# Forget-gate bias of the second layer's causal attention folded into the score matmul through extra contraction rows, with slot and buffer counts retuned

A Trainium2 kernel in Tile, reviewed for correctness before it was run.

## The reference

~~~python
import math
import jax
import jax.numpy as jnp
from jax import lax
import numpy as np
D_MODEL = 1024
BATCH = 1
SEQ = 256
DEPTH = 2
HEAD_DIM = 64
MIX_WIDTH = D_MODEL
N_HEADS_A = (MIX_WIDTH // 2) // (2 * HEAD_DIM)
DV_A = 2 * HEAD_DIM
N_HEADS_B = (MIX_WIDTH // 2) // HEAD_DIM
DILATED_PATTERNS = ((128, 1), (512, 4), (2048, 16))
N_HEADS_C = (MIX_WIDTH // 2) // HEAD_DIM
MOBA_BLOCK = 256
MOBA_TOPK = 3
MOBA_Q_CHUNK = 16
N_HEADS_D = (MIX_WIDTH // 2) // HEAD_DIM
FORGET_BIAS_INIT = 4.0
Q_BLOCK = 128
NUM_BUCKETS = 32
MAX_DISTANCE = 128
N_BIAS_HEADS = max(N_HEADS_A + N_HEADS_B, N_HEADS_C)
D_FF = -(-8 * D_MODEL // (3 * 256)) * 256
LN_EPS = 1e-5
DEEPNORM_ALPHA = (2 * DEPTH) ** 0.25
DEEPNORM_BETA = (8 * DEPTH) ** -0.25
ATTN_SCALE = HEAD_DIM ** -0.5
AB_SIZES = [N_HEADS_A * 2 * HEAD_DIM, N_HEADS_A * 2 * HEAD_DIM, N_HEADS_A * DV_A,
            N_HEADS_B * HEAD_DIM, N_HEADS_B * HEAD_DIM, N_HEADS_B * HEAD_DIM]
CD_SIZES = [N_HEADS_C * HEAD_DIM] * 3 + [N_HEADS_D * HEAD_DIM] * 3 + [N_HEADS_D]
AB_SPLITS = [int(s) for s in np.cumsum(AB_SIZES)[:-1]]
CD_SPLITS = [int(s) for s in np.cumsum(CD_SIZES)[:-1]]
IN_AB = sum(AB_SIZES)
IN_CD = sum(CD_SIZES)
kernel_name = "hybrid_diff_dilated_moba_fox_block"
f32 = jnp.float32
def t5_bucket(dist):
    n = jnp.maximum(dist, 0)
    max_exact = NUM_BUCKETS // 2
    nf = jnp.maximum(n, 1).astype(f32)
    large = max_exact + (jnp.log(nf / max_exact) / math.log(MAX_DISTANCE / max_exact)
                         * (NUM_BUCKETS - max_exact)).astype(jnp.int32)
    large = jnp.minimum(large, NUM_BUCKETS - 1)
    return jnp.where(n < max_exact, n, large)
def t5_bias(table_cols, dist):
    return jnp.moveaxis(table_cols[t5_bucket(dist)], -1, 0).astype(f32)
def layer_norm(x, g, b):
    xf = x.astype(f32)
    mu = xf.mean(-1, keepdims=True)
    var = jnp.square(xf - mu).mean(-1, keepdims=True)
    return ((xf - mu) * lax.rsqrt(var + LN_EPS) * g + b).astype(x.dtype)
def causal_block_attention(q, k, v, map_w, bias_fn):
    B, H, M, T, _ = q.shape
    k_pos = jnp.arange(T)
    def block(q0):
        qb = lax.dynamic_slice_in_dim(q, q0, Q_BLOCK, axis=3)
        q_pos = q0 + jnp.arange(Q_BLOCK)
        s = jnp.einsum('bhmqd,bhmkd->bhmqk', qb, k).astype(f32) + bias_fn(q_pos)
        s = jnp.where(k_pos[None, :] <= q_pos[:, None], s, -jnp.inf)
        p = jnp.einsum('bhmqk,m->bhqk', jax.nn.softmax(s, axis=-1), map_w)
        return jnp.einsum('bhqk,bhkd->bhqd', p.astype(v.dtype), v)
    out = lax.map(block, jnp.arange(T // Q_BLOCK) * Q_BLOCK)
    return jnp.moveaxis(out, 0, 2).reshape(B, H, T, v.shape[-1])
def dilated_attention(q, k, v, table_cols):
    B, H, T, dh = q.shape
    outs, lses = [], []
    for window, dil in DILATED_PATTERNS:
        W = window // dil
        L = T // dil
        nb = -(-L // W)
        pad = nb * W - L
        def strided(a):
            a = a.reshape(B, H, L, dil, a.shape[-1]).swapaxes(2, 3)
            return jnp.pad(a, ((0, 0), (0, 0), (0, 0), (0, pad), (0, 0)))
        def with_prev(a):
            ab = a.reshape(B, H, dil, nb, W, a.shape[-1])
            prev = jnp.pad(ab, ((0, 0), (0, 0), (0, 0), (1, 0), (0, 0), (0, 0)))[:, :, :, :-1]
            return jnp.concatenate([prev, ab], axis=4)
        qb = strided(q).reshape(B, H, dil, nb, W, dh)
        kb = with_prev(strided(k))
        vb = with_prev(strided(v))
        u_q = jnp.arange(nb)[:, None] * W + jnp.arange(W)[None, :]
        u_k = jnp.arange(nb)[:, None] * W + jnp.arange(-W, W)[None, :]
        du = u_q[:, :, None] - u_k[:, None, :]
        valid = (du >= 0) & (du <= W) & (u_k[:, None, :] >= 0)
        bias = t5_bias(table_cols, du * dil)
        s = jnp.einsum('bhrnqd,bhrnkd->bhrnqk', qb, kb).astype(f32) + bias[None, :, None]
        s = jnp.where(valid, s, -jnp.inf)
        m = s.max(-1, keepdims=True)
        p = jnp.exp(s - m)
        den = p.sum(-1)
        o = jnp.einsum('bhrnqk,bhrnkd->bhrnqd', p.astype(vb.dtype), vb) / den[..., None]
        o = o.reshape(B, H, dil, nb * W, dh)[:, :, :, :L].swapaxes(2, 3).reshape(B, H, T, dh)
        lse = (m[..., 0] + jnp.log(den)).reshape(B, H, dil, nb * W)[..., :L]
        outs.append(o)
        lses.append(lse.swapaxes(2, 3).reshape(B, H, T))
    w = jax.nn.softmax(jnp.stack(lses), axis=0)
    return jnp.sum(w[..., None] * jnp.stack(outs), axis=0).astype(q.dtype)
def moba_attention(q, k, v, table_cols):
    B, H, T, dh = q.shape
    n_blk = -(-T // MOBA_BLOCK)
    pad = n_blk * MOBA_BLOCK - T
    kp = jnp.pad(k, ((0, 0), (0, 0), (0, pad), (0, 0)))
    vp = jnp.pad(v, ((0, 0), (0, 0), (0, pad), (0, 0)))
    k_blk = kp.reshape(B, H, n_blk, MOBA_BLOCK, dh)
    v_blk = vp.reshape(B, H, n_blk, MOBA_BLOCK, dh)
    k_mean = k_blk.mean(axis=3)
    top = min(MOBA_TOPK, n_blk)
    b_idx = jnp.arange(B)[:, None, None, None]
    h_idx = jnp.arange(H)[None, :, None, None]
    bias_flat = table_cols.T.reshape(-1).astype(f32)
    in_blk = jnp.arange(MOBA_BLOCK)
    def chunk(q0):
        qc = lax.dynamic_slice_in_dim(q, q0, MOBA_Q_CHUNK, axis=2)
        q_pos = q0 + jnp.arange(MOBA_Q_CHUNK)
        own = q0 // MOBA_BLOCK
        gate = jnp.einsum('bhcd,bhnd->bhcn', qc, k_mean).astype(f32)
        gate = jnp.where(jnp.arange(n_blk) < own, gate, -jnp.inf)
        top_s, top_i = lax.top_k(gate, top)
        sel_ok = jnp.isfinite(top_s)
        k_sel = k_blk[b_idx, h_idx, top_i]
        v_sel = v_blk[b_idx, h_idx, top_i]
        sel_pos = top_i[..., None] * MOBA_BLOCK + in_blk
        sel_bucket = t5_bucket(q_pos[:, None, None] - sel_pos)
        s_sel = (jnp.einsum('bhcd,bhcnkd->bhcnk', qc, k_sel).astype(f32)
                 + bias_flat[h_idx[..., None] * NUM_BUCKETS + sel_bucket])
        s_sel = jnp.where(sel_ok[..., None], s_sel, -jnp.inf)
        own_start = own * MOBA_BLOCK
        k_own = lax.dynamic_slice_in_dim(kp, own_start, MOBA_BLOCK, axis=2)
        v_own = lax.dynamic_slice_in_dim(vp, own_start, MOBA_BLOCK, axis=2)
        own_dist = q_pos[:, None] - (own_start + in_blk)[None, :]
        s_own = (jnp.einsum('bhcd,bhkd->bhck', qc, k_own).astype(f32)
                 + t5_bias(table_cols, own_dist)[None])
        s_own = jnp.where(own_dist >= 0, s_own, -jnp.inf)
        s = jnp.concatenate([s_sel.reshape(B, H, MOBA_Q_CHUNK, top * MOBA_BLOCK), s_own], axis=-1)
        p = jax.nn.softmax(s, axis=-1).astype(v.dtype)
        p_sel = p[..., :top * MOBA_BLOCK].reshape(B, H, MOBA_Q_CHUNK, top, MOBA_BLOCK)
        p_own = p[..., top * MOBA_BLOCK:]
        return (jnp.einsum('bhcnk,bhcnkd->bhcd', p_sel, v_sel)
                + jnp.einsum('bhck,bhkd->bhcd', p_own, v_own))
    out = lax.map(chunk, jnp.arange(T // MOBA_Q_CHUNK) * MOBA_Q_CHUNK)
    return jnp.moveaxis(out, 0, 2).reshape(B, H, T, dh)
def split_heads(a, dh):
    B, T, _ = a.shape
    return a.reshape(B, T, -1, dh).transpose(0, 2, 1, 3)
def merge_heads(a):
    B, H, T, dh = a.shape
    return a.transpose(0, 2, 1, 3).reshape(B, T, H * dh)
def mixer_ab(h, w_in, w_o, lam, subln_g, table, lambda_init):
    B, T, _ = h.shape
    qa, ka, va, qb, kb, vb = jnp.split(h @ w_in, AB_SPLITS, axis=-1)
    qa = qa.reshape(B, T, N_HEADS_A, 2, HEAD_DIM).transpose(0, 2, 3, 1, 4) * ATTN_SCALE
    ka = ka.reshape(B, T, N_HEADS_A, 2, HEAD_DIM).transpose(0, 2, 3, 1, 4)
    va = split_heads(va, DV_A)
    lamf = lam.astype(f32)
    lam_full = (jnp.exp(jnp.sum(lamf[0] * lamf[1])) - jnp.exp(jnp.sum(lamf[2] * lamf[3]))
                + lambda_init)
    map_w = jnp.stack([jnp.ones((), f32), -lam_full])
    table_a = table[:, :N_HEADS_A]
    k_pos = jnp.arange(T)
    bias_a = lambda q_pos: t5_bias(table_a, q_pos[:, None] - k_pos[None, :])[None, :, None]
    oa = causal_block_attention(qa, ka, va, map_w, bias_a).astype(f32)
    oa = oa * lax.rsqrt(jnp.mean(jnp.square(oa), -1, keepdims=True) + LN_EPS)
    oa = (oa * subln_g * (1.0 - lambda_init)).astype(h.dtype)
    ob = dilated_attention(split_heads(qb, HEAD_DIM) * ATTN_SCALE, split_heads(kb, HEAD_DIM),
                           split_heads(vb, HEAD_DIM), table[:, N_HEADS_A:N_HEADS_A + N_HEADS_B])
    return jnp.concatenate([merge_heads(oa), merge_heads(ob)], axis=-1) @ w_o
def mixer_cd(h, w_in, w_o, forget_b, table):
    qc, kc, vc, qd, kd, vd, fd = jnp.split(h @ w_in, CD_SPLITS, axis=-1)
    oc = moba_attention(split_heads(qc, HEAD_DIM) * ATTN_SCALE, split_heads(kc, HEAD_DIM),
                        split_heads(vc, HEAD_DIM), table[:, :N_HEADS_C])
    log_f = jax.nn.log_sigmoid((fd + forget_b).astype(f32)).transpose(0, 2, 1)
    cum = jnp.cumsum(log_f, axis=-1)
    fox_bias = lambda q_pos: (cum[:, :, q_pos, None] - cum[:, :, None, :])[:, :, None]
    od = causal_block_attention((split_heads(qd, HEAD_DIM) * ATTN_SCALE)[:, :, None],
                                split_heads(kd, HEAD_DIM)[:, :, None],
                                split_heads(vd, HEAD_DIM), jnp.ones((1,), f32), fox_bias)
    return jnp.concatenate([merge_heads(oc), merge_heads(od)], axis=-1) @ w_o
def swiglu(h, w_in, w_out):
    g, u = jnp.split(h @ w_in, 2, axis=-1)
    return (jax.nn.silu(g) * u) @ w_out
def setup_inputs(seed: int = 0) -> dict:
    key = jax.random.key(seed)
    ks = jax.random.split(key, 15)
    n_even = (DEPTH + 1) // 2
    n_odd = DEPTH // 2
    nrm = lambda k, shape, std: jax.random.normal(k, shape, f32) * std
    return {
        "x": nrm(ks[0], (BATCH, SEQ, D_MODEL), 1.0),
        "c": nrm(ks[1], (BATCH, D_MODEL), 1.0),
        "rel_bias": nrm(ks[2], (NUM_BUCKETS, N_BIAS_HEADS), 0.5),
        "w_ada": nrm(ks[3], (DEPTH, D_MODEL, 6 * D_MODEL), 0.1 * D_MODEL ** -0.5),
        "b_ada": nrm(ks[4], (DEPTH, 6 * D_MODEL), 0.01),
        "ln_g": 1.0 + nrm(ks[5], (DEPTH, 2, D_MODEL), 0.01),
        "ln_b": nrm(ks[6], (DEPTH, 2, D_MODEL), 0.01),
        "w_in_ab": nrm(ks[7], (n_even, D_MODEL, IN_AB), D_MODEL ** -0.5),
        "diff_lambda": nrm(ks[8], (n_even, 4, HEAD_DIM), 0.1),
        "diff_subln_g": 1.0 + nrm(ks[9], (n_even, DV_A), 0.01),
        "w_in_cd": nrm(ks[10], (n_odd, D_MODEL, IN_CD), D_MODEL ** -0.5),
        "forget_b": FORGET_BIAS_INIT + nrm(ks[11], (n_odd, N_HEADS_D), 0.5),
        "w_o": nrm(ks[12], (DEPTH, MIX_WIDTH, D_MODEL), DEEPNORM_BETA * MIX_WIDTH ** -0.5),
        "w_ffn_in": nrm(ks[13], (DEPTH, D_MODEL, 2 * D_FF), D_MODEL ** -0.5),
        "w_ffn_out": nrm(ks[14], (DEPTH, D_FF, D_MODEL), DEEPNORM_BETA * D_FF ** -0.5),
    }
def reference(x, c, rel_bias, w_ada, b_ada, ln_g, ln_b, w_in_ab, diff_lambda, diff_subln_g,
              w_in_cd, forget_b, w_o, w_ffn_in, w_ffn_out):
    for l in range(DEPTH):
        ada = jax.nn.silu(c) @ w_ada[l] + b_ada[l]
        sh1, sc1, g1, sh2, sc2, g2 = [a[:, None, :] for a in jnp.split(ada, 6, axis=-1)]
        h = x * (1.0 + sc1) + sh1
        if l % 2 == 0:
            i = l // 2
            lambda_init = 0.8 - 0.6 * math.exp(-0.3 * l)
            y = mixer_ab(h, w_in_ab[i], w_o[l], diff_lambda[i], diff_subln_g[i], rel_bias,
                         lambda_init)
        else:
            i = l // 2
            y = mixer_cd(h, w_in_cd[i], w_o[l], forget_b[i], rel_bias)
        x = layer_norm(DEEPNORM_ALPHA * x + (1.0 + g1) * y, ln_g[l, 0], ln_b[l, 0])
        h = x * (1.0 + sc2) + sh2
        y = swiglu(h, w_ffn_in[l], w_ffn_out[l])
        x = layer_norm(DEEPNORM_ALPHA * x + (1.0 + g2) * y, ln_g[l, 1], ln_b[l, 1])
    return x
_drawn_inputs = setup_inputs
def setup_inputs(seed=0):
    import zlib
    import numpy as np
    out = dict(_drawn_inputs(seed))
    spreads = {}
    factors = {'b_ada': 4.064, 'ln_g': 2.671, 'ln_b': 2.732, 'diff_subln_g': 28.063, 'forget_b': 32.632}
    for name, (base, spread) in spreads.items():
        noise = np.random.default_rng([zlib.crc32(name.encode()), seed]).standard_normal(out[name].shape)
        drawn = base * np.exp(spread * noise) if base else spread * noise
        out[name] = jnp.asarray(drawn.astype(out[name].dtype))
    for name, factor in factors.items():
        out[name] = (out[name] * factor).astype(out[name].dtype)
    return out
~~~

## The kernel before

This version passed the check below.

Parts that the change does not touch are left out, as marked.

~~~python
import math
from contextlib import ExitStack
import concourse.bass as bass
import concourse.tile as tile
from concourse import mybir
from concourse._compat import with_exitstack
from concourse.masks import make_identity
F32 = mybir.dt.float32
F32R = mybir.dt.float32r
I32 = mybir.dt.int32
AF = mybir.ActivationFunctionType
OP = mybir.AluOpType
D = 1024
T = 256
DEPTH = 2
DFF = 2816
NU = DFF // 256
KT = 8
NB = 32
EPS = 1e-5
ALPHA = (2 * DEPTH) ** 0.25
LAMBDA_INIT = 0.2
BIG = 1e30
NV = 384
MAGIC = float(0x5F3759DF - (1 << 22) - (1 << 31))
NS = 14
NW = 15
NR = 10
LOW = 200
DEFER = 8
BANK_Y = ((3, 5), (4, 6))
@with_exitstack
def trunk(ctx, tc, x, c, rel_bias, w_ada, b_ada, ln_g, ln_b, w_in_ab, diff_lambda,
          diff_subln_g, w_in_cd, forget_b, w_o, w_ffn_in, w_ffn_out, k_bucket, k_tri, out):
    nc = tc.nc
    V, A, G, PE = nc.vector, nc.scalar, nc.gpsimd, nc.tensor
    ctx.enter_context(tc.manual_schedule(engines={mybir.EngineType.SP}))
    const = ctx.enter_context(tc.tile_pool(name="const", bufs=1))
    slots = ctx.enter_context(tc.tile_pool(name="slots", bufs=NS))
    weights = ctx.enter_context(tc.tile_pool(name="weights", bufs=NW))
    hs = ctx.enter_context(tc.tile_pool(name="hs", bufs=4))
    raws = ctx.enter_context(tc.tile_pool(name="raws", bufs=NR))
    work = ctx.enter_context(tc.tile_pool(name="work", bufs=2))
    small = ctx.enter_context(tc.tile_pool(name="small", bufs=4))
    psum = ctx.enter_context(tc.tile_pool(name="psum", bufs=1, space=bass.MemoryType.PSUM))
    dram = ctx.enter_context(tc.tile_pool(name="dram", bufs=1, space=bass.MemoryType.DRAM))
    def bank(i, name):
        return psum.tile([128, 512], F32, tag=f"b{i}", name=name)
    def s4(shape, name, dt=F32):
        return slots.tile(shape, dt, tag="s4", name=name)
# ... lines 51 to 54 left out
    room = {"ring": 0}
    at = {"dma": 0, "done": 0, "made": 0, "used": 0}
    def split(hi, lo, src):
        A.copy(hi, src)
        V.tensor_tensor(lo, src, hi.bitcast(F32), OP.subtract)
    def load_ahead():
        while at["dma"] < len(stream) and at["dma"] - at["done"] < NR:
            e = stream[at["dma"]]
            if "load" in e:
                e["load"]()
                at["dma"] += 1
                continue
            e["raw"] = raws.tile([128, 1024], F32, tag="raw", name=f"raw{at['dma']}")
            if "before" in e:
                e["before"]()
            for dst, src in e["dmas"](e["raw"]):
                nc.sync.dma_start(dst, src)
            at["dma"] += 1
    def next_piece():
        if at["dma"] == at["done"]:
            load_ahead()
        e = stream[at["done"]]
        if "load" not in e:
            with tc.high_priority(offset=-LOW if room["ring"] else 0):
                if "key" in e:
# ... lines 80 to 82 left out
                    else:
                        hi, lo = (weights.tile([128, 1024], F32R, tag="w", name=f"{p}{n}")
                                  for p in ("hi", "lo"))
                        at["made"] += 1
                    split(hi, lo, e["raw"])
                    pieces[e["key"]] = (hi, lo)
                else:
                    e["work"](e["raw"])
        at["done"] += 1
        load_ahead()
    def pump():
        while at["done"] < len(stream):
            key = stream[at["done"]].get("key")
            if key and key not in spare and at["made"] - at["used"] >= room["ring"]:
# ... lines 97 to 121 left out
    c_raw = const.tile([128, KT], F32, name="c_raw")
    A.dma_start(c_raw, c.rearrange("o (p j) -> p (o j)", p=128))
    ident = const.tile([128, 128], F32, name="ident")
    make_identity(nc, ident)
    ones = const.tile([128, 128], F32, name="ones")
    V.memset(ones, 1.0)
    mhalf = const.tile([128, 1], F32, name="mhalf")
    G.memset(mhalf, -0.5)
    c_sb = const.tile([128, KT], F32, name="c_sb")
    A.activation(c_sb[:, 0:1], ones[:, 0:1], AF.Silu)
    A.activation(c_sb, c_raw, AF.Silu)
    tab = const.tile([33, 12], F32, name="tab")
    G.memset(tab[32:33, :], 1.0)
    kmask = const.tile([128, T], F32, name="kmask")
# ... lines 136 to 138 left out
    xt = [const.tile([128, 1024], F32, name=f"x{t}") for t in range(2)]
# ... lines 140 to 145 left out
    subln = const.tile([128, 1], F32, name="subln")
    fb = const.tile([8, 1], F32, name="fb")
    tri = const.tile([128, 128], F32, name="tri")
    lams = const.tile([128, 2], F32, name="lams")
    nlam = const.tile([128, 1], F32, name="nlam")
# ... lines 151 to 171 left out
    bcol = const.tile([128, 96], F32, name="bcol")
    lncol = const.tile([128, 64], F32, name="lncol")
# ... lines 174 to 207 left out
    def column(ps, n, l, i, k0, name):
        col = ada.get((l, i))
        if col is None:
            col = ada[l, i] = const.tile([128, KT], F32, name=f"col{l}{i}")
        b0 = l * 48 + i * 8 + k0
        V.scalar_tensor_tensor(col[:, k0:k0 + n], ps, 1.0 if i in (1, 4) else 0.0,
                               bcol[:, b0:b0 + n], OP.add, OP.add)
    def flush(b, *want, rest=True):
        while any((l, i) not in ada and all(f[:2] != (l, i) for f in finals) for l, i in want):
            next_piece()
# ... lines 218 to 237 left out
    vecs = dram.tile([16, NV], F32, name="vecs")
# ... lines 239 to 279 left out
    def forget_entry():
        src = w_in_cd[0][:, 3072:3080].rearrange("(k p) n -> p k n", p=128)
        def go(raw):
            fdw.append(const.tile([128, 2, KT, 8], F32R, name="fdw"))
# ... lines 284 to 321 left out
    def mm3(ps, xs, ws, first, last):
        PE.matmul(ps, xs[0], ws[0], start=first, stop=False, skip_group_check=True)
        PE.matmul(ps, xs[0], ws[1], start=False, stop=False, skip_group_check=True)
        PE.matmul(ps, xs[1], ws[0], start=False, stop=last, skip_group_check=True)
    def new_h(name):
        return [[hs.tile([128, 4, T], F32R, tag="h", name=f"h{p}{q}{name}") for q in range(2)]
                for p in range(2)]
    def h_at(h, k, ts=slice(0, T)):
        return h[0][k // 4][:, k % 4, ts], h[1][k // 4][:, k % 4, ts]
    def tok(t):
        return slice(t * 128, t * 128 + 128)
    def unit_q(ps, name, h, t, q, retire):
        hi, lo = piece(name, q)
        for r in range(2):
            k = 2 * q + r
            cs = slice(r * 512, (r + 1) * 512)
            mm3(ps, h_at(h, k, tok(t)), (hi[:, cs], lo[:, cs]), k == 0, k == KT - 1)
            if r == 1 and retire:
                used(name, q)
            yield
    def unit(ps, name, h, t, qs=range(4)):
        for q in qs:
            yield from unit_q(ps, name, h, t, q, t == 1)
    def unit_gu(ps, name, h, b):
        for q in range(4):
            hi, lo = piece(name, q)
            for r in range(2):
                k = 2 * q + r
                hh, hl = h_at(h, k)
                for g in range(2):
# ... lines 352 to 354 left out
                    PE.matmul(p, wh, hh, start=k == 0 and g == 0, stop=False,
                              skip_group_check=True)
                    PE.matmul(p, wh, hl, start=False, stop=False, skip_group_check=True)
                    PE.matmul(p, wl, hh, start=False, stop=k == KT - 1, skip_group_check=True)
                if r == 1 and b == 1:
                    used(name, q)
                yield
    def unit_t_q(ps, name, h, b2, q, retire):
        hi, lo = piece(name, q)
        for r in range(2):
            k = 2 * q + r
            hh, hl = h_at(h, k)
            for b in range(2):
                p = ps[:, b * 256:b * 256 + 256]
                c0 = r * 512 + (b2 * 2 + b) * 128
                wh, wl = hi[:, c0:c0 + 128], lo[:, c0:c0 + 128]
                PE.matmul(p, wh, hh, start=k == 0 and b == 0, stop=False, skip_group_check=True)
                PE.matmul(p, wh, hl, start=False, stop=False, skip_group_check=True)
                PE.matmul(p, wl, hh, start=False, stop=k == KT - 1, skip_group_check=True)
            if r == 1 and retire:
                used(name, q)
            yield
    def evac_t(ps, dst, b2, scale):
        A.activation(dst[:, 2 * b2:2 * b2 + 2], ps.rearrange("p (b t) -> p b t", b=2), AF.Copy,
                     scale=scale)
    def queries(name):
        dst = s4([128, 1024], name).rearrange("p (b t) -> p b t", b=4)
        return dst, lambda ps, b2: evac_t(ps, dst, b2, -0.125)
    def keys(name, E=(A.copy, A.copy)):
        dst = [s4([128, 4, T], f"{name}{b2}") for b2 in range(2)]
        halves = [d.rearrange("p (b e) t -> p b e t", e=2) for d in dst]
        for d in halves:
            for e in range(2):
                G.memset(d[64 - e * 64:128 - e * 64, :, e], 0.0)
        def evac(ps, b2):
            p3 = ps.rearrange("p (b t) -> p b t", b=2)
            for e in range(2):
                own = slice(e * 64, e * 64 + 64)
                E[e](halves[b2][own, :, e], p3[own])
        return dst, evac
    def values(name):
        dst = [s4([128, 8, 128], f"{name}{t}") for t in range(2)]
        for d in dst:
            G.memset(d.rearrange("p (a e) c -> p a (e c)", e=2)[:, :, 64:192], 0.0)
        return dst
    def proj_t(banks, name, h, evac):
        for b2 in range(2):
            ps = bank(banks[b2], f"{name}p{b2}")
            for q in range(4):
                yield from unit_t_q(ps, name, h, b2, q, b2 == 1)
            evac(ps, b2)
    def proj_v(b, name, h, dst, t):
        ps = bank(b, f"{name}p{t}")
        yield from unit(ps, name, h, t)
        a = dst[t].rearrange("p a c -> p (a c)")
        A.copy(bass.AP(tensor=a.tensor, offset=a.offset,
                       ap=[a.ap[0], [256, 4], [192, 2], [1, 64]]),
               ps.rearrange("p (a e d) -> p a e d", a=4, e=2))
    def run(gen, n=None):
        if n is None:
            for _ in gen:
                pass
            return
        for _ in range(n):
            if next(gen, None) is None and gen.gi_frame is None:
                return
    def chain(*gens):
        for g in gens:
            yield from g
    def out_n(ps, t, k, n, first, last, x_at, w):
        c0 = sum(p.shape[-1] for p in ps[t][:n])
        cs = slice(c0, c0 + ps[t][n].shape[-1])
        mm3(ps[t][n], x_at(k, tok(t)), (w[0][:, cs], w[1][:, cs]), first, last)
        yield
    def out_q(ps, t, k, first, last, x_at, w):
        for n in range(2):
            yield from out_n(ps, t, k, n, first, last, x_at, w)
    def rsqrt(v, n, name, s=1.0, E=V):
        y = small.tile([128, n], F32, tag=f"rs_y{n}", name=f"y{name}")
        a = small.tile([128, n], F32, tag=f"rs_a{n}", name=f"a{name}")
        b = small.tile([128, n], F32, tag=f"rs_b{n}", name=f"b{name}")
        E.tensor_scalar(b, v, 0.5 * s, 0.5 * EPS, OP.mult, OP.add)
        E.tensor_scalar(y.bitcast(I32), b.bitcast(I32), -0.5, MAGIC, OP.mult, OP.add)
        for i in range(3):
            if n == 1:
                E.tensor_scalar(a, y, y, b, OP.mult, OP.mult)
                E.tensor_scalar(y, a, -1.5, y, OP.add, OP.mult)
            else:
                E.tensor_tensor(a, y, y, OP.mult)
                E.tensor_tensor(a, a, b, OP.mult)
                E.scalar_tensor_tensor(y, a, -1.5, y, OP.add, OP.mult)
        return y
    def rsqrt1(v, name):
        y, a, b = (small.tile([128, 1], F32, tag=f"rs_{p}1", name=f"{p}{name}") for p in "yab")
        G.tensor_scalar(b, v, EPS, None, OP.add)
        G.tensor_tensor(y, b, mhalf, OP.pow)
        G.tensor_scalar(a, y, y, b, OP.mult, OP.mult)
# ... lines 452 to 455 left out
    def bias_vectors():
        for i in range(2):
            bps = bank((7, 0)[i], f"bps{i}")
            PE.matmul(bps[0:8, 0:NV], tab[:, 4 * i:4 * i + 8], kbt[:, i], start=True, stop=True)
            bv = work.tile([8, NV], F32, tag="lg", name=f"bv{i}", bufs=2)
# ... lines 461 to 469 left out
    def first_cols(q):
        ps = bank(2, f"fin{q}")
        for k in range(4):
            for j in range(2):
                PE.matmul(ps[:, k:k + 1], sums[q][:, j, k * 128:(k + 1) * 128], ones[:, 0:1],
                          start=j == 0, stop=j == 1)
        xp = bank(7, f"xT{q}")
        for t in range(2):
            for k in range(2):
                kk = 2 * q + k
                PE.transpose(xp[:, k * 256 + t * 128:k * 256 + t * 128 + 128],
                             xt[t][:, kk * 128:(kk + 1) * 128], ident)
        return ps, xp
    def first_h(q, ps, xp):
        column(ps[:, 0:2], 2, 0, 1, 2 * q, f"a{q}")
        column(ps[:, 2:4], 2, 0, 0, 2 * q, f"b{q}")
        hf = work.tile([128, 2, T], F32, tag="hf", name=f"hf{q}", bufs=2)
        for k in range(2):
            kk = 2 * q + k
            V.tensor_scalar(hf[:, k], xp[:, k * 256:k * 256 + 256], ada[0, 1][:, kk:kk + 1],
                            ada[0, 0][:, kk:kk + 1], OP.mult, OP.add)
        sl = slice((q % 2) * 2, (q % 2) * 2 + 2)
        split(h[0][q // 2][:, sl], h[1][q // 2][:, sl], hf)
    def qkv(name):
        return s4([128, 1024], name)
    v1 = qkv("v1").rearrange("p (t n) -> p t n", t=2)
    q1, evac_q1 = queries("q1")
    k1, evac_k1 = keys("k1", (V.tensor_copy, A.copy))
    tps = bank(2, "colps")
    with tc.manual_schedule():
        bias_vectors()
        first_sums(0)
        PE.transpose(tps[:, 0:96], rows, ident[0:96, 0:96])
        A.copy(bcol, tps[:, 0:96])
        cols = first_cols(0)
        for q in range(4):
# ... lines 506 to 510 left out
            if q == 3:
                tps = bank(7, "lnps")
                PE.transpose(tps[:, 0:64], lnr, ident[0:64, 0:64])
                A.copy(lncol, tps[:, 0:64])
            piece("k10", q)
            for b2 in range(2):
                run(unit_t_q(psq[b2], "q10", h, b2, q, b2 == 1))
            if q < 3:
                first_sums(q + 1)
                cols = first_cols(q + 1)
                piece("v10", q + 1)
            for b2 in range(2):
                run(unit_t_q(psk[b2], "k10", h, b2, q, b2 == 1))
        for b2 in range(2):
            evac_q1(psq[b2], b2)
            evac_k1(psk[b2], b2)
        for t in range(2):
            A.copy(v1[:, t], psv[t])
    room["ring"] = NW // 2
    pump()
    HALF = (slice(0, 128), slice(128, 384))
    class Map:
        def __init__(self, name):
            self.name = name
        def scores(self, qT, kT, hd, b):
            self.sc = bank(b, f"sc{self.name}")
            k = kT[hd // 4][:, hd % 4]
            PE.matmul(self.sc[:, 0:128], qT[:, hd // 2, 0:128], k[:, 0:128],
                      start=True, stop=True)
            PE.matmul(self.sc[:, 128:384], qT[:, hd // 2, 128:256], k, start=True, stop=True)
        def softmax(self, bias):
            n = self.name
            lg = work.tile([128, 384], F32, tag="lg", name=f"lg{n}", bufs=2)
            mn = small.tile([128, 2], F32, tag="mn", name=f"mn{n}", bufs=4)
            self.den = small.tile([128, 2], F32, tag="den", name=f"den{n}", bufs=8)
            self.pr = work.tile([128, 384], F32, tag="pr", name=f"pr{n}", bufs=4)
            for t, sl in enumerate(HALF):
                V.tensor_tensor_reduce(lg[:, sl], self.sc[:, sl], bias[t], 1.0, 3e38, OP.add,
                                       OP.min, mn[:, t:t + 1])
                A.activation(self.pr[:, sl], lg[:, sl], AF.Exp, bias=mn[:, t:t + 1], scale=-1.0,
                             accum_out=self.den[:, t:t + 1])
        def normalize(self):
            rd = small.tile([128, 2], F32, tag="rd", name=f"rd{self.name}", bufs=4)
            V.reciprocal(rd, self.den)
            for t, sl in enumerate(HALF):
                A.activation(self.pr[:, sl], self.pr[:, sl], AF.Copy, scale=rd[:, t:t + 1])
        def transpose(self, b):
            ps = bank(b, f"pTp{self.name}")
            for i in range(3):
                PE.transpose(ps[:, i * 128:(i + 1) * 128], self.pr[:, i * 128:(i + 1) * 128],
                             ident)
            self.pT = work.tile([128, 384], F32, tag="pT", name=f"pT{self.name}", bufs=3)
            A.copy(self.pT, ps[:, 0:384])
    def pair(name):
        return [s4([128, 4, T], f"o{p}{name}", F32R) for p in range(2)]
    def attend64(qT, kT, vv, bias, name, o, ob):
        maps = [Map(f"{name}{i}") for i in range(8)]
        acc = {}
        def step(s):
            if s < 8:
                maps[s].scores(qT, kT, s, s % 2)
            if 0 <= s - 4 < 8:
                hd = s - 4
                if hd % 4 == 0:
                    acc[0] = bank(ob, f"o{name}{hd}")
                ps = acc[0]
                cs = (hd // 2 % 2) * 256
                pT = maps[hd].pT
                PE.matmul(ps[:, cs:cs + 256], vv[0][:, hd], pT[:, 0:256],
                          start=hd % 2 == 0, stop=False, skip_group_check=True)
                PE.matmul(ps[:, cs + 128:cs + 256], vv[1][:, hd], pT[:, 256:384],
                          start=False, stop=hd % 2 == 1, skip_group_check=True)
            if 0 <= s - 3 < 8:
                maps[s - 3].transpose(2)
# ... lines 585 to 588 left out
            if s - 4 in (3, 7):
                b = (s - 4) // 4 * 2
                split(o[0][:, b:b + 2], o[1][:, b:b + 2],
                      acc[0].rearrange("p (b t) -> p b t", b=2))
        return [lambda s=s: step(s) for s in range(12)]
    def attend_diff(qT, kT, vv, o):
        maps = [Map(f"A{i}") for i in range(8)]
        r0 = small.tile([128, 2, 4], F32, tag="r0", name="r0", bufs=1)
        st = {}
        def step(s):
            if s == 0:
                st["o"] = [bank(b, f"oA{t}") for t, b in enumerate((7, 4))]
            if s < 8:
                maps[s].scores(qT, kT, s, s % 2)
            if s - 3 in (1, 3, 5, 7):
                maps[s - 4].transpose(2)
            if s - 4 in (1, 3, 5, 7):
                hd = (s - 5) // 2
                pT = maps[s - 5].pT
                vs = slice(hd * 128, hd * 128 + 128)
                po = st["o"]
                PE.matmul(po[0][:, vs], pT[:, 0:128], vv[:, 0, vs], start=True, stop=True)
                PE.matmul(po[1][:, vs], pT[:, 128:256], vv[:, 0, vs], start=True, stop=False)
                PE.matmul(po[1][:, vs], pT[:, 256:384], vv[:, 1, vs], start=False, stop=True)
            if 0 <= s - 1 < 8:
                hd = (s - 1) // 2
                maps[s - 1].softmax(bias_of(hd))
            if s - 2 in (1, 3, 5, 7):
                m0, m1 = maps[s - 3], maps[s - 2]
                hd = (s - 3) // 2
                rd = small.tile([128, 2], F32, tag="rd", name=f"rdA{hd}", bufs=4)
# ... lines 620 to 622 left out
                for t, sl in enumerate(HALF):
                    V.scalar_tensor_tensor(m0.pr[:, sl], m1.pr[:, sl], rd[:, t:t + 1],
                                           m0.pr[:, sl], OP.mult, OP.add)
        def post1():
            ssq = small.tile([128, 8], F32, tag="ssq", name="ssq", bufs=1)
            junk = work.tile([128, 128], F32, tag="lg", name="junk", bufs=2)
# ... lines 629 to 633 left out
        def post2():
# ... lines 635 to 641 left out
            for t in range(2):
                osb = work.tile([128, 4, 128], F32, tag="hf", name=f"osbA{t}", bufs=2)
                f = rms[:, t * 4:t * 4 + 4]
                V.tensor_tensor(osb, st["o"][t].rearrange("p (h d) -> p h d", h=4),
                                f[:, :, None].to_broadcast([128, 4, 128]), OP.mult)
                st["osb"].append(osb)
        def post3():
            for t in range(2):
                ps = bank((4, 6)[t], f"oTA{t}")
                for hd in range(4):
                    PE.transpose(ps[:, hd * 128:hd * 128 + 128], st["osb"][t][:, hd], ident)
                p3 = ps.rearrange("p (h t) -> p h t", h=4)
                A.activation(o[0][:, :, tok(t)], p3, AF.Copy, scale=subln)
                V.scalar_tensor_tensor(o[1][:, :, tok(t)], p3, subln,
                                       o[0][:, :, tok(t)].bitcast(F32), OP.mult, OP.subtract)
        return [lambda s=s: step(s) for s in range(12)], [post1, post2, post3]
    def forget(h):
        cumT = const.tile([128, T], F32, name="cumT")
        G.memset(cumT, 0.0)
        ncum = const.tile([128, 2, 8], F32, name="ncum")
        st = {}
        def s1():
            whi, wlo = fdw[0][:, 0], fdw[0][:, 1]
            ps = bank(2, "fd")[0:8, 0:256]
            for k in range(KT):
                hh, hl = h_at(h, k)
                PE.matmul(ps, whi[:, k], hh, start=k == 0, stop=False)
                PE.matmul(ps, whi[:, k], hl, start=False, stop=False)
                PE.matmul(ps, wlo[:, k], hh, start=False, stop=k == KT - 1)
            fw = s4([128, 4, T], "fwork")
            z, e, u, d = (fw[0:8, i] for i in range(4))
            lf = work.tile([8, T], F32, tag="hf", name="lf", bufs=2)
            V.tensor_scalar(z, ps, fb, None, OP.add)
            V.scalar_tensor_tensor(e, z, -1.0, z, OP.mult, OP.min)
            A.activation(e, e, AF.Exp)
            V.tensor_scalar(u, e, 1.0, None, OP.add)
            A.activation(lf, u, AF.Ln)
            V.scalar_tensor_tensor(d, u, -1.0, e, OP.add, OP.subtract)
            V.reciprocal(u, u)
            V.tensor_tensor(d, d, u, OP.mult)
            V.tensor_tensor(lf, lf, d, OP.subtract)
            V.scalar_tensor_tensor(lf, z, 0.0, lf, OP.min, OP.subtract)
            st["lf"] = lf
        def s2():
            lps = bank(2, "lfT")
            for t in range(2):
                PE.transpose(lps[:, t * 8:t * 8 + 8], st["lf"][:, tok(t)], ident[0:8, 0:8])
            st["lfc"] = work.tile([128, 2, 8], F32, tag="lfc", name="lfc", bufs=1)
            V.tensor_copy(st["lfc"], lps[:, 0:16].rearrange("p (t h) -> p t h", t=2))
        def s3():
            cps = bank(2, "cum")
            PE.matmul(cps[0:8, 0:128], st["lfc"][:, 0], tri, start=True, stop=True)
            PE.matmul(cps[0:8, 128:256], st["lfc"][:, 0], ones, start=True, stop=False)
            PE.matmul(cps[0:8, 128:256], st["lfc"][:, 1], tri, start=False, stop=True)
            V.tensor_copy(cumT[0:8], cps[0:8, 0:256])
        def s4_():
            nps = bank(2, "ncum")
            for t in range(2):
                PE.transpose(nps[:, t * 8:t * 8 + 8], cumT[0:8, tok(t)], ident[0:8, 0:8])
            V.tensor_scalar(ncum, nps[:, 0:16].rearrange("p (t h) -> p t h", t=2), -1.0, None,
                            OP.mult)
        return cumT, ncum, [s1, s2, s3, s4_]
    def forget_bias(cumT, ncum, hd):
        ps = bank(2, f"fb{hd}")
        PE.matmul(ps[:, 0:256], ident[:, hd:hd + 1].to_broadcast([128, 128]), cumT,
                  start=True, stop=True)
        bt = work.tile([128, 384], F32, tag="fbias", name=f"fbias{hd}", bufs=2)
        V.scalar_tensor_tensor(bt[:, 0:128], ps[:, 0:128], ncum[:, 0, hd:hd + 1],
                               kmask[:, 128:256], OP.add, OP.add)
        V.scalar_tensor_tensor(bt[:, 128:384], ps[:, 0:256], ncum[:, 1, hd:hd + 1], kmask,
                               OP.add, OP.add)
        return bt[:, 0:128], bt[:, 128:384]
    class Norm:
        def __init__(self, l, i, last=False):
            self.l, self.i, self.last = l, i, last
            if last:
                self.load()
        def load(self):
            l, i = self.l, self.i
            if self.last:
                self.lg, self.lb = (raws.tile([128, 1024], F32, tag="raw", name=f"ln{p}{l}{i}")
                                    for p in "gb")
            else:
                self.lg, self.lb = s4([128, 1024], f"lng{l}{i}"), s4([128, 1024], f"lnb{l}{i}")
            for dst, src in ((self.lg, ln_g), (self.lb, ln_b)):
                row = src[l, i:i + 1, :]
                nc.sync.dma_start(dst, bass.AP(tensor=row.tensor, offset=row.offset,
                                               ap=[[0, 128], [1, 1024]]))
        def scales(self):
            l, i = self.l, self.i
            sc, sh = (ada[l, 4], ada[l, 3]) if i == 0 else (ada[l + 1, 1], ada[l + 1, 0])
            n = (l * 2 + i) * 8
            self.gs = small.tile([128, KT], F32, tag="gs", name=f"gs{l}{i}", bufs=2)
            self.bs = small.tile([128, KT], F32, tag="bs", name=f"bs{l}{i}", bufs=2)
            V.tensor_tensor(self.gs, sc, lncol[:, n:n + 8], OP.mult)
            V.tensor_tensor(self.bs, sc, lncol[:, 32 + n:40 + n], OP.mult)
            V.tensor_tensor(self.bs, self.bs, sh, OP.add)
            self.h = new_h(f"{l}{i}")
        def stats(self, t, ps):
# ... lines 741 to 743 left out
            st = small.tile([128, len(ps), 6], F32, tag=f"st{len(ps)}", name=f"st{l}{i}{t}", bufs=2)
            c0 = 0
            for n, p in enumerate(ps):
                cs = slice(c0, c0 + p.shape[-1])
                c0 = cs.stop
                V.tensor_tensor(p, p, gb[:, cs], OP.mult)
                V.scalar_tensor_tensor(r[:, cs], r[:, cs], ALPHA, p, OP.mult, OP.add)
                V.bn_stats(st[:, n], r[:, cs])
                if n == 0 and self.last and t == 1:
                    self.store(0)
            mv = small.tile([128, 2], F32, tag="mv", name=f"mv{l}{i}{t}", bufs=2)
# ... lines 755 to 759 left out
            nm = small.tile([128, 1], F32, tag="nm", name=f"nm{l}{i}{t}", bufs=2)
            V.scalar_tensor_tensor(nm, mv[:, 0:1], -1.0, rstd, OP.mult, OP.mult)
            A.activation(r[:, 512:1024], r[:, 512:1024], AF.Identity, bias=nm, scale=rstd)
            V.tensor_scalar(r[:, 0:512], r[:, 0:512], mv[:, 0:1], rstd, OP.subtract, OP.mult)
        def store(self, t):
            r, (mv, rstd) = xt[t], self.mr
            halves = [slice(n * 512, n * 512 + 512) for n in range(2)]
            for cs in halves:
                V.scalar_tensor_tensor(r[:, cs], r[:, cs], mv[:, 0:1], self.lg[:, cs],
                                       OP.subtract, OP.mult)
            for n, cs in enumerate(halves):
                V.scalar_tensor_tensor(r[:, cs], r[:, cs], rstd, self.lb[:, cs],
                                       OP.mult, OP.add)
                (nc.sync, A)[n].dma_start(out[0, t * 128:(t + 1) * 128, cs], r[:, cs])
        def turn(self, t, banks):
            self.xn = [bank(b, f"xnT{self.l}{self.i}{t}{e}") for b, e in zip(banks, "va")]
            for kk in range(KT):
                s = self.xn[kk // 2 % 2][:, (kk // 4 * 2 + kk % 2) * 128:][:, 0:128]
                PE.transpose(s, xt[t][:, kk * 128:(kk + 1) * 128], ident)
        def fill(self, t):
            for q in range(2):
                hf = work.tile([128, 4, 128], F32, tag="hf", name="hf", bufs=2)
# ... lines 782 to 790 left out
        def finish(self):
            self.load()
            for t in range(2):
                V.tensor_tensor(xt[t], xt[t], self.lg, OP.mult)
                V.tensor_tensor(xt[t], xt[t], self.lb, OP.add)
    def weave(main, steps, per):
        for i, s in enumerate(steps):
            s()
            run(main, per[i] if isinstance(per, list) else per)
    def feed_forward(l, h, prior):
# ... lines 801 to 807 left out
        def gu_evac(j, t, ps):
            sg = work.tile([128, 256], F32, tag="lg", name=f"sg{l}{j}{t}", bufs=2)
# ... lines 810 to 820 left out
        def gu_hidden(j, b, ps):
            if b == 0:
                hid[j] = s4([128, 2, 2, T], f"hid{l}{j}", F32R)
            sg = work.tile([128, 256], F32, tag="lg", name=f"sg{l}{j}{b}", bufs=2)
# ... lines 825 to 827 left out
        def fo_n(t, kk, n, retire):
            yield from out_n(f, t, kk, n, kk == 0, kk == 2 * NU - 1,
                             lambda kk, ts: (hid[kk // 2][:, 0, kk % 2, ts],
                                             hid[kk // 2][:, 1, kk % 2, ts]),
                             piece(f"fo{l}", kk))
# ... lines 833 to 838 left out
        last = l == DEPTH - 1
        f.extend([[bank(b, f"f{l}{t}{n}") for n, b in enumerate(BANK_Y[t])] for t in range(2)])
        if last:
            f[1][1:] = [f[1][1][:, 0:256], bank(2, f"f{l}12")[:, 0:256]]
        for j, t in ((0, 0), (1, 0), (0, 1), (1, 1)):
            ps = gu_bank(j, t)
            main = unit(ps, f"fi{l}_{j}", h, t)
            run(main, 4)
            if (j, t) != (0, 0):
# ... lines 848 to 850 left out
        for j in range(2, NU):
# ... lines 852 to 859 left out
            if j % 2:
                flush(0 if last else 7)
            run(fo_q(j - 2, 0, False))
            if j - 2 < NU - DEFER // 2:
                run(fo_q(j - 2, 1, True))
            if j == 4:
                prior.finish()
        norm = Norm(l, 1, last)
        flush(0 if last else 7, (l, 5), rest=False)
        for n in range(2):
            for kk in range(2 * NU - 4, 2 * NU):
# ... lines 871 to 881 left out
            norm.fill(0)
        norm.stats(1, f[1])
        if last:
            norm.store(1)
        else:
            norm.turn(1, (2, 7))
            norm.fill(1)
        return norm
    for l in range(DEPTH):
        v2 = values(f"v2_{l}")
        if l:
            v1 = values("v1c")
            for t, banks in enumerate(((3, 5), (4, 6))):
                run(proj_v(banks[0], "v11", h, v1, t))
                run(proj_v(banks[1], "v21", h, v2, t))
            cumT, ncum, fsteps = forget(h)
            (q1, evac_q1), (k1, evac_k1) = queries("q1c"), keys("k1c")
            main = chain(proj_t((3, 5), "q11", h, evac_q1), proj_t((4, 6), "k11", h, evac_k1))
            weave(main, fsteps, 6)
            run(main)
        (q2, evac_q2), (k2, evac_k2) = queries(f"q2_{l}"), keys(f"k2_{l}")
        o1 = pair(f"1_{l}")
        main = chain(proj_t((3, 5), f"q2{l}", h, evac_q2), proj_t((3, 5), f"k2{l}", h, evac_k2))
        if l == 0:
            steps, post = attend_diff(q1, k1, v1, o1)
            lambdas()
            weave(main, steps, 2)
        else:
            steps = attend64(q1, k1, v1, bias_of,
                             "C", o1, 7)
            weave(main, steps, 3)
        run(main)
        flush(2)
        o2 = pair(f"2_{l}")
        y = []
        def wo_n(t, k, n, retire):
            o = o1 if k < 4 else o2
            yield from out_n(y, t, k, n, k == 0, k == 7,
                             lambda k, ts: (o[0][:, k % 4, ts], o[1][:, k % 4, ts]),
                             piece(f"wo{l}", k))
            if retire:
# ... lines 923 to 926 left out
        def wo_first():
            for t in range(2):
                y.append([bank(b, f"y{l}{t}{n}") for n, b in enumerate(BANK_Y[t])])
            for k in range(4):
                yield from wo_q(0, k, False)
                if k < 2:
                    yield from wo_q(1, k, True)
        main = wo_first()
        if l == 0:
            main = chain(*[proj_v(3 + 2 * t, "v20", h, v2, t) for t in range(2)], main)
        if l == 0:
            steps = attend64(q2, k2, v2, lambda hd: bias_of(8 + hd), "B", o2, 7)
            for i, p in enumerate(post):
                steps.insert(2 * i, p)
            n = [3] * 3 + [2] * len(steps)
        else:
            biases = {}
            steps = attend64(q2, k2, v2, lambda hd: biases[hd], "D", o2, 7)
            def fb_step(hd):
                return lambda: biases.update({hd: forget_bias(cumT, ncum, hd)})
            for i in range(7, 0, -1):
                steps.insert(i, fb_step(i))
            steps.insert(0, fb_step(0))
            n = 1
        if l:
            norm.finish()
        weave(main, steps, n)
        run(main)
        flush(2, (l, 2), rest=False)
        norm = Norm(l, 0)
        for n in range(2):
            for k in range(4, 8):
                run(wo_n(0, k, n, False))
        norm.stats(0, y[0])
        flush(2, (l, 4), (l, 3))
        norm.scales()
        for k in range(2, 4):
            run(wo_q(1, k, True))
        for n in range(2):
            for k in range(4, 8):
# ... lines 967 to 977 left out
_INS = ["x", "c", "rel_bias", "w_ada", "b_ada", "ln_g", "ln_b", "w_in_ab", "diff_lambda",
# ... lines 979 to 995 left out
def kernel(**inputs):
# ... lines 997 to 1001 left out
    named = {n: inputs[n] for n in _INS}
    named.update(_constants())
    for name, a in named.items():
        a = np.ascontiguousarray(a)
        arrays[f"in_{name}_dram"] = a
        args.append(nc.dram_tensor(f"in_{name}_dram", a.shape, mybir.dt.from_np(a.dtype),
                                   kind="ExternalInput").ap())
    args.append(nc.dram_tensor("out_0_dram", (1, T, D), F32, kind="ExternalOutput").ap())
# ... lines 1010 to 1014 left out
~~~

## The change

The forgetting attention adds cum[q] − cum[k] to every score. The old code built a [128, 384] bias tile per head with a matmul and two vector operations. The new code stores that layer's queries in the same zero-padded per-head layout as its keys. It then writes cumulative sums and one-hot head selectors into the unused half of the partitions, so the score matmul produces the biased score and one constant causal mask serves all heads. The bias tiles and one pT buffer are dropped, and the SBUF this frees pays for the extra query slot.

~~~diff
--- before.py
+++ after.py
@@ -22,9 +22,9 @@
 LAMBDA_INIT = 0.2
 BIG = 1e30
 NV = 384
 MAGIC = float(0x5F3759DF - (1 << 22) - (1 << 31))
-NS = 14
+NS = 15
 NW = 15
 NR = 10
 LOW = 200
 DEFER = 8
@@ -379,8 +379,10 @@
                      scale=scale)
     def queries(name):
         dst = s4([128, 1024], name).rearrange("p (b t) -> p b t", b=4)
         return dst, lambda ps, b2: evac_t(ps, dst, b2, -0.125)
+    def scaled(dst, src):
+        A.activation(dst, src, AF.Copy, scale=-0.125)
     def keys(name, E=(A.copy, A.copy)):
         dst = [s4([128, 4, T], f"{name}{b2}") for b2 in range(2)]
         halves = [d.rearrange("p (b e) t -> p b e t", e=2) for d in dst]
         for d in halves:
@@ -534,11 +536,11 @@
             self.name = name
         def scores(self, qT, kT, hd, b):
             self.sc = bank(b, f"sc{self.name}")
             k = kT[hd // 4][:, hd % 4]
-            PE.matmul(self.sc[:, 0:128], qT[:, hd // 2, 0:128], k[:, 0:128],
-                      start=True, stop=True)
-            PE.matmul(self.sc[:, 128:384], qT[:, hd // 2, 128:256], k, start=True, stop=True)
+            q = qT[hd // 4][:, hd % 4] if isinstance(qT, list) else qT[:, hd // 2]
+            PE.matmul(self.sc[:, 0:128], q[:, 0:128], k[:, 0:128], start=True, stop=True)
+            PE.matmul(self.sc[:, 128:384], q[:, 128:256], k, start=True, stop=True)
         def softmax(self, bias):
             n = self.name
             lg = work.tile([128, 384], F32, tag="lg", name=f"lg{n}", bufs=2)
             mn = small.tile([128, 2], F32, tag="mn", name=f"mn{n}", bufs=4)
@@ -558,9 +560,9 @@
             ps = bank(b, f"pTp{self.name}")
             for i in range(3):
                 PE.transpose(ps[:, i * 128:(i + 1) * 128], self.pr[:, i * 128:(i + 1) * 128],
                              ident)
-            self.pT = work.tile([128, 384], F32, tag="pT", name=f"pT{self.name}", bufs=3)
+            self.pT = work.tile([128, 384], F32, tag="pT", name=f"pT{self.name}", bufs=2)
             A.copy(self.pT, ps[:, 0:384])
     def pair(name):
         return [s4([128, 4, T], f"o{p}{name}", F32R) for p in range(2)]
     def attend64(qT, kT, vv, bias, name, o, ob):
@@ -655,11 +657,9 @@
                 V.scalar_tensor_tensor(o[1][:, :, tok(t)], p3, subln,
                                        o[0][:, :, tok(t)].bitcast(F32), OP.mult, OP.subtract)
         return [lambda s=s: step(s) for s in range(12)], [post1, post2, post3]
     def forget(h):
-        cumT = const.tile([128, T], F32, name="cumT")
-        G.memset(cumT, 0.0)
-        ncum = const.tile([128, 2, 8], F32, name="ncum")
+        cumT = const.tile([8, T], F32, name="cumT")
         st = {}
         def s1():
             whi, wlo = fdw[0][:, 0], fdw[0][:, 1]
             ps = bank(2, "fd")[0:8, 0:256]
@@ -692,26 +692,21 @@
             cps = bank(2, "cum")
             PE.matmul(cps[0:8, 0:128], st["lfc"][:, 0], tri, start=True, stop=True)
             PE.matmul(cps[0:8, 128:256], st["lfc"][:, 0], ones, start=True, stop=False)
             PE.matmul(cps[0:8, 128:256], st["lfc"][:, 1], tri, start=False, stop=True)
-            V.tensor_copy(cumT[0:8], cps[0:8, 0:256])
-        def s4_():
-            nps = bank(2, "ncum")
-            for t in range(2):
-                PE.transpose(nps[:, t * 8:t * 8 + 8], cumT[0:8, tok(t)], ident[0:8, 0:8])
-            V.tensor_scalar(ncum, nps[:, 0:16].rearrange("p (t h) -> p t h", t=2), -1.0, None,
-                            OP.mult)
-        return cumT, ncum, [s1, s2, s3, s4_]
-    def forget_bias(cumT, ncum, hd):
-        ps = bank(2, f"fb{hd}")
-        PE.matmul(ps[:, 0:256], ident[:, hd:hd + 1].to_broadcast([128, 128]), cumT,
-                  start=True, stop=True)
-        bt = work.tile([128, 384], F32, tag="fbias", name=f"fbias{hd}", bufs=2)
-        V.scalar_tensor_tensor(bt[:, 0:128], ps[:, 0:128], ncum[:, 0, hd:hd + 1],
-                               kmask[:, 128:256], OP.add, OP.add)
-        V.scalar_tensor_tensor(bt[:, 128:384], ps[:, 0:256], ncum[:, 1, hd:hd + 1], kmask,
-                               OP.add, OP.add)
-        return bt[:, 0:128], bt[:, 128:384]
+            V.tensor_copy(cumT, cps[0:8, 0:256])
+        return cumT, [s1, s2, s3]
+    def forget_rows(cumT, qT, kT):
+        for d, at, sign in ((kT, 0, 1.0), (qT, 32, -1.0)):
+            for b2 in range(2):
+                for e in range(2):
+                    heads = d[b2].rearrange("p (b e) t -> p b e t", e=2)[:, :, e]
+                    r = slice(64 - e * 64 + at, 72 - e * 64 + at)
+                    V.tensor_scalar(heads[r], cumT[:, None, :].to_broadcast([8, 2, T]), sign,
+                                    None, OP.mult)
+                    r = slice(96 - e * 64 - at, 104 - e * 64 - at)
+                    unit = ident[0:8, 4 * b2 + e:4 * b2 + e + 3:2]
+                    G.tensor_copy(heads[r], unit[:, :, None].to_broadcast([8, 2, T]))
     class Norm:
         def __init__(self, l, i, last=False):
             self.l, self.i, self.last = l, i, last
             if last:
@@ -893,14 +888,15 @@
             v1 = values("v1c")
             for t, banks in enumerate(((3, 5), (4, 6))):
                 run(proj_v(banks[0], "v11", h, v1, t))
                 run(proj_v(banks[1], "v21", h, v2, t))
-            cumT, ncum, fsteps = forget(h)
+            cumT, fsteps = forget(h)
             (q1, evac_q1), (k1, evac_k1) = queries("q1c"), keys("k1c")
             main = chain(proj_t((3, 5), "q11", h, evac_q1), proj_t((4, 6), "k11", h, evac_k1))
             weave(main, fsteps, 6)
             run(main)
-        (q2, evac_q2), (k2, evac_k2) = queries(f"q2_{l}"), keys(f"k2_{l}")
+        q2, evac_q2 = keys("q2_1", (scaled, scaled)) if l else queries("q2_0")
+        k2, evac_k2 = keys(f"k2_{l}")
         o1 = pair(f"1_{l}")
         main = chain(proj_t((3, 5), f"q2{l}", h, evac_q2), proj_t((3, 5), f"k2{l}", h, evac_k2))
         if l == 0:
             steps, post = attend_diff(q1, k1, v1, o1)
@@ -939,16 +935,12 @@
             for i, p in enumerate(post):
                 steps.insert(2 * i, p)
             n = [3] * 3 + [2] * len(steps)
         else:
-            biases = {}
-            steps = attend64(q2, k2, v2, lambda hd: biases[hd], "D", o2, 7)
-            def fb_step(hd):
-                return lambda: biases.update({hd: forget_bias(cumT, ncum, hd)})
-            for i in range(7, 0, -1):
-                steps.insert(i, fb_step(i))
-            steps.insert(0, fb_step(0))
-            n = 1
+            forget_rows(cumT, q2, k2)
+            masks = kmask[:, 128:256], kmask
+            steps = attend64(q2, k2, v2, lambda hd: masks, "D", o2, 7)
+            n = 2
         if l:
             norm.finish()
         weave(main, steps, n)
         run(main)
~~~

## The check

The check is the build for the chip, then a run in the instruction-level simulator with its race detector on. The run must end, and the outputs must be finite and agree with the reference within bounds. The ways it can end:

A. it passes
B. a data race: two accesses to the same memory (SBUF, PSUM or DRAM) that nothing orders, a PSUM bank conflict among them
C. a semaphore race: a wait that different increments can meet, or an increment or clear that is not ordered with a wait and can change what the wait sees
D. deadlock or hang: instructions wait on each other for ever, whether the build finds the cycle, the simulator stops, or the run times out
E. NaN or inf turns up in an output or on the way
F. wrong values: finite, but they differ from the reference by more than the check allows
G. a read of memory that was never written or still holds another tile's data, or an access out of bounds
H. the build refuses the kernel: no space, an operand or instruction that the hardware rules do not allow, or a check of the builder such as low-precision accumulation
I. the chip stops the program with an error

## The review, before the run

**Algebra of the added rows.** `keys` places head 4·b2+2b+e at `[b2][:, 2b+e]`, with data in partitions e·64 to e·64+63 and zeros in the other half.
- For e=0, k gets cum at 64–71 and the selector at 96–103. q gets the selector at 64–71 and −cum at 96–103.
- For e=1 the ranges are 0–7 and 32–39, paired the same way.
- `ident[0:8, 4 * b2 + e:4 * b2 + e + 3:2]` selects columns 4·b2+e and 4·b2+e+2, the heads for b=0 and b=1.
- The product adds cum_k[hd] − cum_q[hd]. Queries are scaled by −0.125 and softmax takes exp(min − lg), so the negated bias has the right sign. It equals the old `ncum` plus broadcast `cumT`.

**Masks.** `masks = kmask[:, 128:256], kmask` are the operands that `forget_bias` added before. Their widths 128 and 256 match `HALF`.

**Uninitialised reads.** The memsets in `keys` cover all 64 foreign rows of each q2 head, and `scaled` writes the 64 own rows. `cumT` is now [8, T] and is filled whole by `V.tensor_copy(cumT, cps[0:8, 0:256])`. No reader needs rows 8–127 any more.

**Ordering.** GpSimd memset, ScalarE evacuation, VectorE and GpSimd row writes, then the PE read, all touch tracked pool tiles. `forget_rows` is called after `run(main)` has emitted both projections and before the D steps. The local names `at` and `unit` shadow outer ones only inside `forget_rows`.

**Slots of tag s4, layer 1.** Among the first writes are, in order, v2 (2), v1c (2), k1c (2), fwork, q1c, q2 (2), k2 (2), o1 (2), then lng/lnb (2), then o2 (2); `bias0`, `bias1`, the stream's `acc` tiles and `gb12` take slots of this tag too.
- Through o1 this is 14 with fwork and 13 once `s1` is done.
- With the two norm rows these make 15, which equals `NS`; the bias, `acc` and `gb12` tiles come on top, so some slots have to be given back first. The same tiles came to 12+2=14 in the old code, which had 14 slots.
- o2 can take slots that v1c, q1c and k1c free after the C attention. Nothing that frees them waits on o2 or on the SP loads of lng/lnb.
- Layer 0 keeps its tile count and gains a slot.

**pT with two buffers.** In `attend64`, step s consumes `maps[s-4].pT` and then makes `maps[s-3].pT`. In `attend_diff` each pT is consumed one step after it is made. Two buffers are enough. The accumulator in bank 7 is split at s=7, before head 4's product at s=8.

**SBUF.** The change adds 4096 bytes per partition for the slot. It removes 3072 (fbias, two buffers), 1536 (one pT) and 64 (ncum). The total shrinks. `cumT` costs the same per partition, since allocation reserves all 128.

**PSUM.** The bias matmuls and `ncum` transposes leave bank 2, and no new bank user appears. The q2 evacuation reads the same projection banks, now in two half-partition copies on ScalarE.

**Interleaving.** `wo_first` yields 12 times, and 12 steps with n=2 cover it. The order of `piece` calls is unchanged, so the weight ring sees the same sequence.

**Operand rules.** The row writes start at partitions 0, 32, 64 and 96 and span 8, while their sources start at 0. Each has a single SBUF tensor input, so the rule in the Trainium skill's "VectorE: DVE Perf Modes" about two SBUF inputs in different quadrants does not apply.

**Numerics.** The fp32 matmul already carried `cumT` before. The scaled `forget_b` is about 130 ± 16, so cum is nearly zero and large-term cancellation cannot arise.

**Least trust.** `G.tensor_copy(heads[r], unit[:, :, None]...)` deserves the least trust. It shifts partitions on GpSimd from 0–7 to another quadrant, its source has a step-2 slice and a broadcast, and it overwrites rows an earlier GpSimd memset wrote. The Trainium skill's "GPSIMD Engine Reference" warns that consecutive Pool instructions do not order different cores. Here the tile dependencies must supply the wait, and the pool tiles give the scheduler what it needs. Slot exhaustion is next, because the tiles counted already fill `NS`.

Chances: A 82%, B 3%, C 1%, D 4%, E 1%, F 3%, G 1%, H 5%, I 0%.

Forecast: A

## The result

The version passed the check. It also gave the right result on a Trainium2 chip.

## Which parts matter

Each of these was run through the same check:

- the change without its part at lines 562 to 562 (from `self.pT = work.tile([128, 384], F32, tag="pT", name=f"pT{self.name}", `) of the kernel before: was refused by the build ("ValueError: Not enough space for pool "small" with 1.875 kb per partition, max_allocated=0 in MemoryType.SB. There was 1.125 kb per partition left /   Pool allocated at kernel.py:44 /   line 1003, in kernel: trunk(tc, *args)")

## Why

**SBUF space.** This is the one place that a run with a part left out decides.
- The fifteenth slot costs 4096 bytes per partition, since `s4([128, 1024], ...)` in F32 is that size.
- The change drops two `fbias` buffers (3072 bytes), one `pT` buffer (1536) and `ncum` (64). That is 4672 in all, a net saving of 576.
- With three `pT` buffers kept, the savings are only 3136, and the layout grows by 960.
- That version was refused: pool "small" needed 1.875 kb and 1.125 kb were left, a shortfall of 0.75 kb.
- Returning 1.5 kb with `bufs=2` leaves about 0.75 kb spare, so the cut in `pT` is part of what makes the change build.

**Two pT buffers.** In `attend64`, step s reads `maps[hd].pT` with hd = s−4, and only then calls `maps[s - 3].transpose(2)`, which makes the next tile. The slot it takes last served head s−5, whose matmuls came one step earlier. In `attend_diff` each pT is made in one step and read in the next. No tile waits on a reader that comes after it.

**Rows that carry the bias.** `keys` zeroes the foreign half of each head with `G.memset`, and the evacuation writes only the own half. `forget_rows` comes later in the code, after `run(main)` has drained both projections. For e=0 its ranges are 64–71 and 96–103, and for e=1 they are 0–7 and 32–39. All lie in the foreign half, so no projected value is overwritten and `scaled` does not scale the new rows.

The accesses are to pool tiles, and Tile orders them by dependency. Had the rows been emitted before the memset, they would have been zeroed.

**Pairing and sign.** For k, `at` is 0: cum at 64, selector at 96 (e=0). For q, `at` is 32: cum at 96, selector at 64. Each cum row therefore meets a selector row.

The selector columns 4·b2+e and 4·b2+e+2 are the heads at positions e and 2+e of that tile. The sum is cum_k − cum_q, and the softmax takes exp(mn − lg), so the sign suits queries scaled by −0.125. It matches the old `ncum` plus broadcast `cumT`.

**Slots.** By first writes in layer 1, v2, v1c, q1c, k1c, q2, k2 and o1 hold 13 slots once `fwork` is gone. The rows `lng` and `lnb` make 15 with those, which is `NS`; `bias0`, `bias1` and `gb12` use slots of the same tag, so the fit relies on slots that the C attention gives back. The D attention's o2 can take slots that v1c, q1c and k1c give back after the C attention, which precedes it in code. Fourteen slots with this change were not run, so whether that would stall or lock is open.

**What the evidence does not settle.** The passing result says little about the bias itself. The inputs multiply `forget_b` by 32.632, which puts it near 130. There log-sigmoid is almost zero, so cum is almost zero. A flipped sign, a wrong head column or an unpaired selector would change the attention weights by next to nothing (selectors that meet each other add the same constant to every score of a row, which the softmax cancels). Those three points rest on reading the code. The check does support that the foreign rows are written and finite, that the own rows survive, and that the mask and the new query layout are right. A run with a `forget_b` that makes the gates matter was not run.

## On a chip

The version also gave the right result on a Trainium2 chip, so a separate hardware failure did not appear there. The Trainium skill's "GPSIMD Engine Reference" says consecutive Pool instructions are no barrier between its cores. The case it measures is a read of rows that another core wrote; `G.tensor_copy(heads[r], ...)` overwrites rows that the memset wrote, a neighbouring case that needs the same ordering. With cum near zero, a selector misplaced within the foreign half, or one still holding the memset's zeros, would hardly show in the output, on the chip or in the simulator.

## The review in hindsight

The forecast was right. Of its arguments, the coverage of the zeroed half and the byte count of 4096 added against 3072, 1536 and 64 removed bear on the pass; the algebra of the row pairing agrees with the code, but the check hardly tests it. The run with three `pT` buffers, refused for space, agrees with that count. The review did not add that without the `pT` cut the total grows by 960 bytes; the refused run shows that the cut was required rather than optional.

One step was right but left something out. "cum is nearly zero and large-term cancellation cannot arise" was used only as comfort about rounding. The same fact means the check barely exercises the rewritten bias. A sign or head error there could pass, so this should have been stated as a limit on what a pass would prove.

## What to carry to other kernels

When a change pays for a new buffer by shrinking others, add up the bytes per partition for the whole change and for each saving on its own, because one small cut may be what lets it build. When a buffer count drops, find in code order the step that last reads each tile and the step that first writes its successor. When a bias moves into extra contraction rows, check that the rows lie outside the data, that every value row meets its selector, and that the test inputs make the term large enough for an error to show.
